# A change to a kernel

A Trainium2 kernel in raw Bass. Each change is traced through the code before it is run; then its result is given, and at the end why.

## The inputs

From the reference program:

~~~python
D_MODEL = 1024
BATCH = 1
SEQ = 256
DEPTH = 2
EPS = 1e-6
ROPE_THETA = 10000.0
D_FF = 2816
CONV_K = 4
BLOCK = 128
D_MIX = 2 * D_MODEL
SSD_WIDTH = D_MIX // 2
SSD_HEAD_DIM = 64
SSD_HEADS = SSD_WIDTH // SSD_HEAD_DIM
SSD_GROUPS = 2
SSD_STATE = 128
SSD_CONV_DIM = SSD_WIDTH + 2 * SSD_GROUPS * SSD_STATE
SSD_CHUNK = 128
ML_WIDTH = D_MIX - SSD_WIDTH
ML_HEADS = 4
ML_V_DIM = ML_WIDTH // ML_HEADS
ML_QK_DIM = ML_V_DIM // 2
ML_CHUNK = 128
HY_SPLITS = (SSD_WIDTH, SSD_CONV_DIM, SSD_HEADS, ML_HEADS * ML_QK_DIM, ML_HEADS * ML_QK_DIM,
             ML_WIDTH, ML_WIDTH, ML_HEADS, ML_HEADS)
HY_IN = sum(HY_SPLITS)
ATT_HEAD_DIM = 64
ATT_HEADS = D_MODEL // ATT_HEAD_DIM
IDX_HEADS = ATT_HEADS // 2
IDX_DIM = ATT_HEAD_DIM
TOPK_MAX = 256
SA_SPLITS = (ATT_HEADS * ATT_HEAD_DIM, ATT_HEAD_DIM, ATT_HEAD_DIM, IDX_HEADS * IDX_DIM, IDX_DIM, IDX_HEADS)
SA_IN = sum(SA_SPLITS)
N_EVEN = (DEPTH + 1) // 2
N_ODD = DEPTH // 2
GRID_W = 64
NA_HEADS = 8
NA_HEAD_DIM = 64
def setup_inputs(seed=0):
    out = dict(first_inputs(seed))
    for name, value in second_inputs(seed + 1).items():
        if name != "x":
            out[name + "_2"] = value
    return out
def setup_inputs(seed=0):
    import zlib
    import numpy as np
    out = dict(_drawn_inputs(seed))
    spreads = {}
    factors = {'hy_conv_b': 2.89,
     'hy_d_skip': 3.611,
     'hy_igate_bias': 64.0,
     'hy_mlstm_norm': 3.438,
     'sa_q_norm': 8.0,
     'sa_k_norm': 8.0,
     'na_q_norm_2': 8.0,
     'na_k_norm_2': 8.0,
     'na_rpb_2': 5.971,
     'gla_gf_up_2': 2.669,
     'gla_gf_bias_2': 22.546,
     'gla_gb_bias_2': 43.04,
     'gla_out_norm_2': 3.886,
     'mla_cq_norm_2': 8.0,
     'mla_ckv_norm_2': 8.0,
     'mla_q_norm_2': 8.0,
     'mla_k_norm_2': 8.0,
     'ffn2_norm_2': 2.696,
     'gla_gb_up_2': 8.0}
    for name, (base, spread) in spreads.items():
        noise = np.random.default_rng([zlib.crc32(name.encode()), seed]).standard_normal(out[name].shape)
        drawn = base * np.exp(spread * noise) if base else spread * noise
        out[name] = __import__('jax').numpy.asarray(drawn.astype(out[name].dtype))
    for name, factor in factors.items():
        out[name] = (out[name] * factor).astype(out[name].dtype)
    return out
~~~

## The kernel

This version passes the check below. Parts that the changes do not touch are left out, as marked.

~~~python
from contextlib import ExitStack
import concourse.bass as bass
import numpy as np
from concourse import mybir
F32 = mybir.dt.float32
F32R = mybir.dt.float32r
BF16 = mybir.dt.bfloat16
I32 = mybir.dt.int32
ALU = mybir.AluOpType
ACT = mybir.ActivationFunctionType
AX = mybir.AxisListType
P = 128
S = 256
TT = S // P
D = 1024
KD = D // P
FF = 2816
# ... lines 18 to 21 left out
SLOTS = 4
LEAD = 3
SLOT = 2048
COLS = 256
CHUNKS = FF // COLS
FF_K = FF // P
DOWN_KS = ((0, 8), (8, 16), (16, FF_K))
# ... lines 29 to 51 left out
SA_TILES = (4, 5, 6, 0, 1, 2, 3)
SA_W = [min(COLS, SA_IN - i * COLS) for i in SA_TILES]
# ... lines 54 to 77 left out
C_ID, C_CAUS_T, C_INV = 0, 128, 256
# ... lines 79 to 83 left out
FFN_PIECES = [SLOT] * FFN_UP + [COLS * (k1 - k0) for _ in range(4) for k0, k1 in DOWN_KS]
MIXER_PIECES = [[SLOT] * (6 + 4 + 12 + 8), [KD * w for w in SA_W] + [SLOT] * 4]
MIXER_PIECES += [[(k1 - k0) * 2 * Z_HALF for k0, k1 in Z_FIRST_KS] + [SLOT] * 2 + [2 * MLA_H * MLA_QK] + [SLOT] * 11
                 + [SLOT] * (3 * (4 + 2) + 4)] * 2
STAGES = 3 * len(MIXER_PIECES)
# ... lines 89 to 102 left out
    for at, m in ((C_LE, i <= j), (C_GT, i > j), (C_GE, i >= j), (C_LT, i < j)):
# ... lines 104 to 114 left out
        self.at = {}
    def __call__(self, sem, n=1):
        self.at[sem.name] = self.at.get(sem.name, 0) + n
# ... lines 118 to 132 left out
        self.see, self.banks, self.piece = Tally(), Banks(), 0
    def link(self, ins):
        ins.then_inc(self.step, 1)
        self.e.wait_ge(self.step, self.see(self.step))
# ... lines 137 to 139 left out
def two_blocks(nc, A, out):
    with ExitStack() as ctx:
        def sb(name, shape, dt=F32, where=ctx):
            return where.enter_context(nc.sbuf_tensor(name, shape, dt))
        def sem(name):
            return ctx.enter_context(nc.semaphore(name))
        xT = sb("xT", [P, KD, S])
        hT = sb("hT", [P, 2, KD, S], F32R)
        with ExitStack() as m:
            raw = sb("raw", [P, SLOTS, SLOT], where=m)
        part_lo = sb("part_lo", [P, SLOTS, SLOT], F32R)
        part_hi = sb("part_hi", [P, SLOTS, SLOT], F32R)
# ... lines 152 to 178 left out
        down_rows = silu_gate[:, 1, :].rearrange("p (f s) -> p f s", f=2)
        square_rows = squares[:, :].rearrange("p (b f s) -> p b f s", b=4, f=2)
        stat = sb("stat", [P, 4, 32])
        x_tok = squares[:, :].rearrange("p (a d) -> p a d", a=TT)
        gdec = sb("gdec", [P, 2, 2, 4])
        heads4 = sb("heads4", [ML_H, 1])
        acc = ctx.enter_context(nc.psum_tensor("acc", [P, 4, 512], F32))
        bank = ctx.enter_context(nc.psum_tensor("bank", [P, 4, 512], F32))
# ... lines 187 to 194 left out
        with ExitStack() as m:
            ff = sb("ff", [P, 2, FF_K, S], F32R, where=m)
# ... lines 197 to 288 left out
        raw_in = [sem(f"raw_in{i}") for i in range(SLOTS)]
# ... lines 290 to 293 left out
        piece_done = sem("piece_done")
# ... lines 295 to 309 left out
        gl_flip, gl_flipped = sem("gl_flip_full"), sem("gl_flip_taken")
        na_src, mla_src, c_squares, c_roots = sem("na_src"), sem("mla_src"), sem("c_squares"), sem("c_roots")
        gl_in, gl_log, gl_decays = sem("gl_in"), sem("gl_log"), sem("gl_decays")
        gla_ke, gla_qk, gla_state, go_ready, gr_ready = (
            sem("gla_ke"), sem("gla_qk"), sem("gla_state"), sem("go_ready"), sem("gr_ready"))
        gt_free, mla_max, mla_norm = sem("gt_free"), sem("mla_max"), sem("mla_norm")
        bias_in = sem("na_bias_in")
# ... lines 317 to 322 stand in the diff
        down_low, down_added, first_full, first_ready = (
            sem("down_low_rows"), sem("down_added"), sem("last_pair_first_full"), sem("last_pair_first_ready"))
        out_full = sem("out_full")
        acc_full, acc_taken = sem("acc_full"), sem("acc_taken")
        x_ready, hT_hi, hT_ready = sem("x_ready"), sem("hT_hi"), sem("hT_ready")
        x_squares, sums_ready, sums_full = sem("x_squares"), sem("sums_ready"), sem("sums_full")
# ... lines 329 to 339 left out
        x_token = sem("x_token")
# ... lines 341 to 346 left out
        steps = {n: sem(f"{n}_step") for n in ("pe", "act", "dve", "pool", "sp")}
        ident = const[:, C_ID:C_ID + P]
# ... lines 349 to 376 left out
        def load(t, src):
# ... lines 378 to 381 left out
            dst = raw[:, n % SLOTS, 0:k * src.shape[2]].rearrange("p (k c) -> p k c", k=k)
            t.e.dma_start(dst, src).then_inc(raw_in[n % SLOTS], 16)
# ... lines 384 to 391 left out
        def split_hi(t, n):
            if n < len(PIECES):
                size = PIECES[n]
                t.e.wait_ge(raw_in[n % SLOTS], 16 * (n // SLOTS + 1))
                t.e.activation(part_hi[:, n % SLOTS, 0:size], raw[:, n % SLOTS, 0:size], ACT.Copy).then_inc(hi_ready, 1)
        def split_lo(t, n):
            if n < len(PIECES):
                size = PIECES[n]
                t.e.wait_ge(hi_ready, n + 1)
                t.e.tensor_tensor(part_lo[:, n % SLOTS, 0:size], raw[:, n % SLOTS, 0:size],
                                  part_hi[:, n % SLOTS, 0:size].bitcast(F32), ALU.subtract).then_inc(lo_ready, 1)
# ... lines 403 to 408 left out
        def through(t):
            return SLOTS + t.piece
        def arrived(t):
# ... lines 412 to 414 left out
            return n % SLOTS
        def slot_cols(s, part, w=COLS):
            return parts[part][:, s, 0:KD * w].rearrange("p (k c) -> p k c", k=KD)
# ... lines 418 to 435 left out
        def ffn_sync(t, wg, wu, wd):
# ... lines 437 to 447 left out
            for b in range(4):
                for k0, k1 in DOWN_KS:
                    load(t, down[:, k0:k1, b * COLS:(b + 1) * COLS])
        def up_banks(c, which):
            return (acc if c % 2 else bank)[:, 2 * which:2 * which + 2, :]
        def high_of(banks):
            return banks[:, :, 0:S]
        def low_of(banks):
            return banks[:, :, S:2 * S]
        def down_banks(b):
# ... lines 458 to 473 stand in the diff
            def narrow(f, ks):
                for k in ks:
                    if f == 0:
                        hi_k(k)
                    pe.matmul(up_banks(0, 0)[:, f, 0:S], slot_cols(s, 1)[:, k, f * P:(f + 1) * P], hT[:, 0, k, :],
                              start=(k == 0), stop=False, skip_group_check=True)
            def both(f, ks):
                for k in ks:
                    if f == 0:
                        both_k(k)
                    mm = pe.matmul(up_banks(0, 0)[:, f, :].rearrange("p (h s) -> p h s", h=2),
                                   slot_cols(s, 0)[:, k, f * P:(f + 1) * P], hT[:, :, k, :], start=False,
                                   stop=(k == KD - 1), skip_group_check=True)
                return mm
            for f in range(2):
                narrow(f, range(0, KD - 2))
                both(f, range(0, KD - 2))
            for k in (KD - 2, KD - 1):
                for f in range(2):
                    narrow(f, (k,))
# ... lines 494 to 496 left out
        def ffn_up_opening(t, hi_k, both_k):
            pe = t.e
            for g in range(2):
                ks = range(g * KD // 2, (g + 1) * KD // 2)
# ... lines 501 to 504 left out
                for f in range(2):
                    for k in ks:
                        if f == 0:
                            hi_k(k)
                        pe.matmul(up_banks(0, 0)[:, f, 0:S], slot_cols(0, 1)[:, k, f * P:(f + 1) * P], hT[:, 0, k, :],
                                  start=(k == 0), stop=False, skip_group_check=True)
                for k in ks:
                    both_k(k)
                    for f in range(2):
                        mm = pe.matmul(up_banks(0, 0)[:, f, :].rearrange("p (h s) -> p h s", h=2),
                                       slot_cols(0, 0)[:, k, f * P:(f + 1) * P], hT[:, :, k, :], start=False,
                                       stop=(k == KD - 1), skip_group_check=True)
            mm.then_inc(piece_done, 1)
        def down_tile(pe, rows_hl, moving, d, first, last, passes=PASSES):
            for g, w in passes:
                mm = pe.matmul(acc[:, d // 2, (d % 2) * S:(d % 2 + 1) * S], rows_hl(w)[:, d * P:(d + 1) * P], moving(g),
# ... lines 521 to 538 stand in the diff
            all_taken(t)
            if k == 0:
                ffn_up_opening(t, *hT_waits(t))
            else:
                ffn_up_first(t, arrived(t), *hT_waits(t))
            ffn_up(t, 0, arrived(t), 1, between=lambda: root_col_tensor(t, acc[:, 3, :]))
            done = CHUNKS * k
            for c in range(1, CHUNKS):
                for which in range(2):
                    s = arrived(t)
                    if c == 1 and which == 0:
                        pe.wait_ge(acc_taken, 4 * t.acc_uses)
                    if c == 1 and which == 1:
# ... lines 552 to 555 left out
                    if c > 1:
                        pe.wait_ge(up_out if which else gate_out, done + c - 1)
                    if c == 2 and which == 1:
                        pe.wait_ge(root_row_ready, t.roots)
                    ffn_up(t, c, s, which)
            last_of_acc, last_of_bank = done + CHUNKS - 1, done + CHUNKS
            room = ((gate_out, last_of_acc), (gate_out, last_of_bank), (up_out, last_of_bank), (up_out, last_of_acc))
            for b in range(4):
                for j, (k0, k1) in enumerate(DOWN_KS):
                    s = arrived(t)
                    if j == 0:
                        pe.wait_ge(*room[b])
# ... lines 568 to 584 stand in the diff
            for c in range(CHUNKS):
                n = CHUNKS * k + c
                v = silu_gate[:, c % 2, :]
                act.wait_ge(piece_done, SLOTS + p + 2 * c + 1)
                if c:
                    act.wait_ge(gate_out, n)
                else:
                    act.wait_ge(sums_ready, 3 * (k // 2) + 2 * (k % 2) + 1)
                act.activation(low_rows[:, 0, :, :], low_of(up_banks(c, 0)), ACT.Copy).then_inc(gate_low, 1)
# ... lines 594 to 597 left out
                act.wait_ge(piece_done, SLOTS + p + 2 * c + 2)
                if c:
                    act.wait_ge(up_out, n)
                act.activation(low_rows[:, 1, :, :], low_of(up_banks(c, 1)), ACT.Copy).then_inc(up_low, 1)
# ... lines 602 to 612 left out
                act.activation(ff[:, 0, 2 * c:2 * c + 2, :], v.rearrange("p (f s) -> p f s", f=2), ACT.Copy)\
# ... lines 614 to 616 left out
        def ffn_down_scalar(t, at):
            act = t.e
            def high(k):
                act.activation(hT[:, 0, k, :], xT[:, k, :], ACT.Copy, scale=gain[:, at + k:at + k + 1]).then_inc(hT_hi, 1)
            def low_out(f0, f1):
                act.activation(down_rows[:, f0:f1, :], low_of(down_banks(b))[:, f0:f1, :], ACT.Copy).then_inc(down_low, 1)
            for b in range(4):
                next_hi(t)
                next_hi(t)
                if at is None and b:
                    x_out_scalar(t, b - 1)
                if b < 3:
                    act.wait_ge(piece_done, SLOTS + t.piece + 1)
                    low_out(0, 2)
                    next_hi(t)
                    act.wait_ge(x_ready, t.see(x_ready))
                    if at is not None:
# ... lines 634 to 646 stand in the diff
                if at is not None:
                    act.activation(square_rows[:, b, :, :], xT[:, 2 * b:2 * b + 2, :], ACT.Square).then_inc(x_squares, 1)
            next_hi(t)
# ... lines 650 to 658 stand in the diff
            for c in range(CHUNKS):
                n = CHUNKS * k + c
                v = silu_gate[:, c % 2, :].rearrange("p (f s) -> p f s", f=2)
                dve.wait_ge(piece_done, SLOTS + p + 2 * c + 1)
                dve.wait_ge(gate_low, n + 1)
                dve.tensor_tensor(v, high_of(up_banks(c, 0)), low_rows[:, 0, :, :], ALU.add).then_inc(gate_out, 1)
# ... lines 665 to 671 left out
                dve.wait_ge(piece_done, SLOTS + p + 2 * c + 2)
                dve.wait_ge(up_low, n + 1)
                dve.tensor_tensor(up_rows, high_of(up_banks(c, 1)), low_rows[:, 1, :, :], ALU.add).then_inc(up_out, 1)
# ... lines 675 to 687 left out
                dve.tensor_tensor(ff[:, 1, 2 * c:2 * c + 2, :], v, ff[:, 0, 2 * c:2 * c + 2, :].bitcast(F32), ALU.subtract)\
# ... lines 689 to 691 left out
        def ffn_down_vector(t, at):
            dve = t.e
            def added(k0, k1, sig):
                v, f0, f1 = xT[:, k0:k1, :], k0 % 2, k0 % 2 + k1 - k0
                dve.wait_ge(down_low, t.see(down_low))
                dve.scalar_tensor_tensor(v, high_of(down_banks(b))[:, f0:f1, :], 0.5, v, ALU.mult, ALU.add)\
                    .then_inc(down_added, 1)
                dve.wait_ge(down_added, t.see(down_added))
                dve.scalar_tensor_tensor(v, down_rows[:, f0:f1, :], 0.5, v, ALU.mult, ALU.add).then_inc(sig, 1)
                dve.wait_ge(sig, t.see(sig))
            def low(k):
                dve.wait_ge(hT_hi, t.see(hT_hi))
                dve.scalar_tensor_tensor(hT[:, 1, k, :], xT[:, k, :], gain[:, at + k:at + k + 1],
                                         hT[:, 0, k, :].bitcast(F32), ALU.mult, ALU.subtract).then_inc(hT_ready, 1)
            for b in range(4):
                next_lo(t)
                next_lo(t)
                if b < 3:
                    dve.wait_ge(piece_done, SLOTS + t.piece + 1)
                    added(2 * b, 2 * b + 2, x_ready)
                    next_lo(t)
                    if at is not None:
# ... lines 714 to 726 stand in the diff
                    if b:
                        t.link(dve.tensor_tensor(square_rows[:, 0, :, :], square_rows[:, 0, :, :], square_rows[:, b, :, :],
                                                 ALU.add))
            if at is not None:
                dve.tensor_tensor(sums[:, :], squares[:, 0:S], squares[:, S:2 * S], ALU.add).then_inc(sums_ready, 1)
            next_lo(t)
# ... lines 733 to 745 left out
        def root_row_tensor(t, out):
            pe = t.e
            pe.wait_ge(root_col_ready, t.see(root_col_ready))
            for a in range(TT):
                mm = pe.matmul(out[:, a * P:(a + 1) * P], root_col[:, a:a + 1].to_broadcast([P, P]), ident,
# ... lines 751 to 753 left out
        def pre_scalar(t, at):
            act = t.e
            for b in range(4):
                act.wait_ge(x_ready, t.see(x_ready))
                for k in (2 * b, 2 * b + 1):
                    act.activation(hT[:, 0, k, :], xT[:, k, :], ACT.Copy, scale=gain[:, at + k:at + k + 1])\
                        .then_inc(hT_hi, 1)
            act.activation(squares[:, :], xT[:, :, :].rearrange("p k s -> p (k s)"), ACT.Square).then_inc(x_squares, 1)
# ... lines 762 to 768 left out
        def acc_filled(t, b, all_told=False):
            if b < 3 or all_told:
                t.e.wait_ge(acc_full, t.see(acc_full))
            else:
                t.e.wait_ge(piece_done, SLOTS + t.piece + 2)
        def add_vector(t, b, scale):
            dve = t.e
            acc_filled(t, b, scale is None)
            v = xT[:, 2 * b:2 * b + 2, :]
            if scale is None:
# ... lines 779 to 781 left out
            ins.then_inc(x_ready, 1)
            dve.wait_ge(x_ready, t.see(x_ready))
            dve.sem_inc(acc_taken, 1)
            t.see(acc_taken)
        def pre_vector(t, at, scale):
# ... lines 787 to 789 left out
            def low(b):
                dve.wait_ge(hT_hi, t.see(hT_hi, 2))
                for k in (2 * b, 2 * b + 1):
                    dve.scalar_tensor_tensor(hT[:, 1, k, :], xT[:, k, :], gain[:, at + k:at + k + 1],
                                             hT[:, 0, k, :].bitcast(F32), ALU.mult, ALU.subtract).then_inc(hT_ready, 1)
# ... lines 795 to 868 left out
        def flip_tensor(t, src, n, rows_out=P, order=None):
            pe, out = t.e, []
            pe.wait_ge(flip_src, t.see(flip_src))
            for k0 in range(0, n, 2):
                b = claim(t)
                out.append((taken[b], t.banks.uses[b]))
                for k in range(k0, min(k0 + 2, n)):
                    for a in range(TT):
                        o = (k - k0) * S + a * P
                        mm = pe.transpose(bank[0:rows_out, b, o:o + P], src(k, a), ident if order is None else order)
                mm.then_inc(full[b], 1)
            return out
        def flip_out(t, dst, n, scale, rows_out, mine):
            for k0 in range(0, n, 2):
# ... lines 883 to 886 left out
                ks = range(k0, min(k0 + 2, n))
                if not callable(scale):
                    parts = [(dst[0:rows_out, k0:k0 + len(ks), :],
                              bank[0:rows_out, b, 0:len(ks) * S].rearrange("p (k s) -> p k s", s=S), scale)]
                else:
                    parts = [(dst[0:rows_out, k, :], bank[0:rows_out, b, (k - k0) * S:(k - k0 + 1) * S], scale(k))
                             for k in ks]
                for o, i, g in parts:
                    if mine == 0:
                        ins = t.e.activation(o, i, ACT.Copy, scale=1.0 if g is None else g)
                    else:
                        ins = t.e.tensor_scalar(o, i, 1.0 if g is None else g, None, ALU.mult)
# ... lines 899 to 916 left out
        def split_flip_scalar(t, dst, n, scale=None):
            for k0 in range(0, n, 2):
                b = filled(t)
                if scale is None:
# ... lines 921 to 925 left out
        def split_flip_vector(t, dst, n, scale=None, signal=True):
            if signal:
                t.e.sem_inc(flip_src, 1)
            for k0 in range(0, n, 2):
                b = filled(t)
                t.e.wait_ge(flip_hi, t.see(flip_hi))
                if scale is None:
# ... lines 933 to 939 left out
        def project_tensor(t, widths, feature_major=False, h_waits=None, root=False):
            pe = t.e
            for i, w in enumerate(widths):
                s = arrived(t)
                b = claim(t, by_piece=True)
                def product(a, k, p, q, first, last, both=False):
                    if feature_major:
                        return pe.matmul(bank[:, b, a * S:(a + 1) * S], slot_cols(s, q)[:, k, a * P:(a + 1) * P],
                                         hT[:, p, k, :], start=first, stop=last)
                    return pe.matmul(bank[:, b, a * COLS:a * COLS + w], hT[:, p, k, a * P:(a + 1) * P],
                                     slot_cols(s, q, w)[:, k, :], start=first, stop=last, skip_group_check=both)
                if h_waits:
                    for ks in (range(KD - 1), range(KD - 1, KD)):
                        for a in range(2):
                            for k in ks:
# ... lines 955 to 958 left out
                            for k in ks:
# ... lines 960 to 982 left out
        def pair_tensor(t, pair, g, s=None, parts=range(TT)):
            pe = t.e
            if s is None:
                s = arrived(t)
            for a in parts:
                for k in range(4):
                    for p, q in PASSES:
                        mm = pe.matmul(bank_of(pair[a]), hT[:, p, 4 * g + k, a * P:(a + 1) * P],
# ... lines 991 to 996 left out
        def pair_scalar(t, pair, dst, done, func=ACT.Copy, scale=root_col):
            for a in range(TT):
                if a == 0:
                    t.e.wait_ge(full[pair[0]], t.banks.filled[pair[0]])
                else:
                    t.e.wait_ge(piece_done, SLOTS + done)
# ... lines 1003 to 1070 left out
        def out_piece(t, actT, k0, first=False, last=False):
            pe = t.e
            s = arrived(t)
            for d in range(KD):
                for k in (k0, k0 + 1):
                    mm = down_tile(pe, lambda w: slot_rows(s, w)[:, k - k0, :], lambda g: actT[:, g, k, :], d,
                                   first and k == k0, last and k != k0)
# ... lines 1078 to 1080 left out
        def hybrid_tensor(t):
# ... lines 1082 to 1087 left out
            def gates(ks, passes):
                for k in ks:
                    for p, q in passes:
                        (low_k if q else hi_k)(k)
                        mm = pe.matmul(bank[0:GATES, b, 0:S], w_gates_s[:, p, k, :], hT[:, q, k, :],
# ... lines 1093 to 1109 left out
            for h in range(2):
                pe.wait_ge(hy_xs, h + 1)
                for c in range(TT):
                    b = claim(t)
                    for k in range(4):
                        mm = pe.transpose(bank[:, b, k * P:(k + 1) * P], conv[:, 4 * h + k, c * P:(c + 1) * P], ident)
                    mm.then_inc(full[b], 1)
            b = claim(t)
            for g in range(SSD_G):
                mm = pe.transpose(bank[:, b, g * P:(g + 1) * P], conv[:, 8 + g, 0:P], ident)
# ... lines 1120 to 1131 left out
            def spread(n, h):
                b = claim(t)
                for j in range(2):
                    pe.matmul(bank[:, b, j * S:(j + 1) * S], picks[:, h + j:h + j + 1].to_broadcast([P, P]),
                              split_rows[:, n, :], start=(j == 0), stop=False, skip_group_check=True)
                pe.matmul(bank_of(b).rearrange("p (k n) -> p k n", k=4), hy_ident[:, :], masks, start=False, stop=True,
                          skip_group_check=True).then_inc(full[b], 1)
# ... lines 1139 to 1192 left out
            for h in range(ML_H):
                mm = pe.transpose(bank[:, b, h * P:(h + 1) * P], mk[:, h, 0:P], ident)
# ... lines 1195 to 1266 left out
        def hybrid_scalar(t):
# ... lines 1268 to 1293 left out
            def v_out(dst):
                b = t.banks.take(by_piece=True)
                act.wait_ge(piece_done, SLOTS + t.piece + 1)
# ... lines 1297 to 1407 left out
        def hybrid_vector(t):
# ... lines 1409 to 1423 left out
            def xbc_out(i, b, piece):
                dve.wait_ge(piece_done, SLOTS + piece)
# ... lines 1426 to 1437 left out
            first = []
# ... lines 1439 to 1563 left out
            k1 = qk_bank()
# ... lines 1565 to 1815 left out
        def head_views(ap, at, heads, d=64):
# ... lines 1817 to 1831 left out
        def sparse_scalar(t):
            act = t.e
            tiles = [sa[:, :, i * COLS:i * COLS + w] for i, w in zip(SA_TILES, SA_W)]
# ... lines 1835 to 1837 left out
            def out_of(j, b=None):
# ... lines 1839 to 1841 left out
                act.wait_ge(piece_done, SLOTS + n0 + j + 1)
# ... lines 1843 to 1863 left out
            first = out_of(3)
# ... lines 1865 to 1867 left out
            act.wait_ge(*first)
# ... lines 1869 to 1877 left out
            squares_of(tiles[4], 4).then_inc(squares_ready, 1)
# ... lines 1879 to 1893 left out
            squares_of(tiles[5], 0).then_inc(sa_late_squares, 1)
# ... lines 1895 to 1914 left out
            for j in range(1, SA_H // 2 + 2):
# ... lines 1916 to 1919 left out
                if j == 1:
                    act.wait_ge(*last)
                    squares_of(tiles[6], 4).then_inc(sa_late_squares, 1)
# ... lines 1923 to 1925 left out
                if j > 1:
                    act.wait_ge(sa_value, j - 1)
                    act.activation(hT[:, 0, j - 2, :], bank[:, value_bank, 0:S], ACT.Copy).then_inc(sa_out_hi, 1)
# ... lines 1929 to 1942 left out
        def sparse_vector(t):
# ... lines 1944 to 1997 left out
            first = head_views(sa, 0, 8)
# ... lines 1999 to 2135 left out
        def branch_tensor(t, k0, second_half=None):
# ... lines 2137 to 2201 left out
        def na_tensor(t, l, pair):
# ... lines 2203 to 2234 left out
            for i in range(NA_H + 3):
# ... lines 2236 to 2246 left out
                if i >= 4 and i % 2 == 0:
# ... lines 2248 to 2251 left out
                    for st in range(TT):
                        for h in (h0, h0 + 1):
                            r = lo(h)
                            mm = pe.matmul(acc[r:r + 64, 3, 0:S], z[:, st, Z_NV + h * 64:Z_NV + (h + 1) * 64],
                                           soft_pT[:, h % 2, st * S:(st + 1) * S], start=(st == 0), stop=(st == TT - 1),
                                           skip_group_check=True)
# ... lines 2258 to 2462 left out
        def gla_vector(t, l):
# ... lines 2464 to 2466 left out
            for d in range(2):
# ... lines 2468 to 2470 left out
                for n in range(3):
                    c = n if d == 0 else 3 - n
                    for j in range(2):
                        o = (2 * j + n // 2) * P
                        added = bank[:, of_half[c % 2], o:o + P]
# ... lines 2476 to 2515 left out
        def mla_tensor(t, l, go_made):
# ... lines 2517 to 2530 left out
            for i in range(MLA_H + 3):
                if i < MLA_H and i % 2 == 0:
# ... lines 2533 to 2539 left out
                    for a in range(TT):
                        for h, b in zip((i, i + 1), pair):
                            r = 64 * (h % 2)
                            mm = pe.matmul(bank[:, b, a * S:(a + 1) * S], lqrT[r:r + 64, h // 2, a * P:(a + 1) * P],
                                           lkrT[r:r + 64, h // 2, :], start=False, stop=True, skip_group_check=True)
# ... lines 2545 to 2548 left out
                if 0 <= h < MLA_H:
                    pe.wait_ge(mla_norm, MLA_H * l + h + 1)
                    b = claim(t)
                    for st in range(TT):
                        for a in range(TT):
                            o = st * S + a * P
                            mm = pe.transpose(bank[:, b, o:o + P], soft[:, h % 3, a, st * P:(st + 1) * P], ident)
# ... lines 2556 to 2570 left out
        def mla_scalar(t, l):
            act = t.e
            pair = None
            def fill(i):
# ... lines 2575 to 2579 left out
                elif i < 5:
# ... lines 2581 to 2654 left out
        def triple_tensor(t, l):
# ... lines 2656 to 2659 left out
            first = [claim(t, by_piece=(j == 3)) for j in range(4)]
            for n, (k0, k1) in enumerate(Z_FIRST_KS):
                s = arrived(t)
                for j, b in enumerate(first):
                    a, c = j // 2, j % 2 * Z_HALF
                    for k in range(k0, k1):
                        for p, q in PASSES:
                            if j == 0:
                                (low_k if p else hi_k)(k)
                            mm = pe.matmul(bank[:, b, 0:Z_HALF], hT[:, p, k, a * P:(a + 1) * P],
                                           slot_part(s, q, k1 - k0, 2 * Z_HALF)[:, k - k0, c:c + Z_HALF],
                                           start=(k == 0 and p + q == 0), stop=(k == KD - 1 and p == 1))
                    if k1 == KD and j < 3:
# ... lines 2673 to 2679 left out
            for b in first:
# ... lines 2681 to 2684 left out
            for d in range(2):
                for a in range(TT):
                    mm = pe.transpose(acc[0:16, 1, d * S + a * P:d * S + (a + 1) * P],
                                      z[:, a, Z_GL + 16 * d:Z_GL + 16 * d + 16], ident)
# ... lines 2689 to 2697 left out
            for i, n in enumerate((3, 4)):
# ... lines 2699 to 2736 left out
            def flip_mix(half):
                pe.wait_ge(mix_ready, t.see(mix_ready))
                for k0 in (4 * half, 4 * half + 2):
                    b = claim(t)
                    for k in (k0, k0 + 1):
                        for a in range(TT):
                            mm = pe.transpose(bank[:, b, (k - k0) * S + a * P:(k - k0) * S + (a + 1) * P],
                                              mix[:, a, k * P:(k + 1) * P], ident)
                    mm.then_inc(full[b], 1)
                    banks.append(evicted(t, b))
            def out_tile(s, d, k, passes=PASSES):
                return down_tile(pe, lambda w: slot_rows(s, w)[:, k % 2, :], lambda g: hT[:, g, k, :], d, k == 0,
# ... lines 2749 to 2778 left out
        def triple_scalar(t, l):
            act = t.e
            first = [t.banks.take(by_piece=(j == 3)) for j in range(4)]
# ... lines 2782 to 2784 left out
            for j, b in enumerate(first):
# ... lines 2786 to 2788 left out
                else:
                    act.wait_ge(piece_done, SLOTS + t.piece + 1)
                act.activation(z[:, a, o:o + Z_HALF], bank[:, b, 0:Z_HALF], ACT.Copy, scale=root_col[:, a:a + 1])\
                    .then_inc(taken[b], 1)
            for b in first:
# ... lines 2794 to 2812 left out
            for i, n in enumerate((3, 4)):
# ... lines 2814 to 2873 left out
            for k0 in range(0, KD, 2):
# ... lines 2875 to 2877 left out
                act.activation(hT[:, 0, k0:k0 + 2, :], halves(b), ACT.Copy, scale=0.5).then_inc(mix_hi, 1)
# ... lines 2879 to 2882 left out
        def triple_vector(t, l):
# ... lines 2884 to 2908 left out
            for at, table in zip((R_MQ, R_MK), tables):
                lo, hi = (rows[:, at + P + n:at + P + n + 32].unsqueeze(1).to_broadcast([P, TT, 32]) for n in (0, 32))
                for n, (c, g) in enumerate(((cos, lo), (sin, hi), (sin, lo), (cos, hi))):
# ... lines 2912 to 2936 left out
            def turn(lo, hi, table, out_lo, out_hi, tmp):
                for n, v in enumerate((lo, hi, lo, hi)):
# ... lines 2939 to 2989 left out
            for k0 in range(0, KD, 2):
# ... lines 2991 to 2995 left out
                dve.scalar_tensor_tensor(hT[:, 1, k0:k0 + 2, :], halves(b), 0.5, hT[:, 0, k0:k0 + 2, :].bitcast(F32),
# ... lines 2997 to 3019 left out
        def setup_vector(t):
# ... lines 3021 to 3024 left out
            dve.tensor_copy(hy_ident[:, :], ident)
# ... lines 3026 to 3047 left out
        def _(sp):
            t = Thread(sp, steps["sp"])
            for half in range(2):
                c = slice(half * 512, (half + 1) * 512)
                sp.dma_start(x_tok[:, :, c], A["x"][0].rearrange("(a p) d -> p a d", p=P)[:, :, c]).then_inc(x_in[half], 16)
            for n in range(4):
# ... lines 3054 to 3064 stand in the diff
            smalls.append((dst, src))
        at = 0
        for name in ("ffn_norm", "mix_norm", "ffn1_norm_2", "mix_norm_2", "ffn2_norm_2"):
            v = A[name].rearrange("l i (k p) -> (l i k) p", p=P) if len(A[name].shape) == 3 else \
                A[name].rearrange("l (k p) -> (l k) p", p=P)
            small(gain_rows[at:at + v.shape[0], 0, :], v)
            at += v.shape[0]
        at = 0
# ... lines 3073 to 3101 left out
        def _(act):
            t = Thread(act, steps["act"])
            act.dma_start(ident, A["constants"][:, 0:P]).then_inc(ident_in, 16)
# ... lines 3105 to 3108 left out
            for b in range(4):
                act.wait_ge(x_ready, t.see(x_ready))
                for k in (2 * b, 2 * b + 1):
                    act.activation(hT[:, 0, k, :], xT[:, k, :], ACT.Copy, scale=gain[:, k:k + 1]).then_inc(hT_hi, 1)
# ... lines 3113 to 3115 left out
            act.activation(squares[:, :], xT[:, :, :].rearrange("p k s -> p (k s)"), ACT.Square).then_inc(x_squares, 1)
# ... lines 3117 to 3125 left out
        def _(pool):
# ... lines 3127 to 3134 left out
            pool.wait_ge(piece_done, SLOTS + len(FFN_PIECES) + len(MIXER_PIECES[0]) - 7)
# ... lines 3136 to 3138 left out
            def layer_rows(l):
                for d, v in enumerate((A["gla_gf_bias_2"], A["gla_gb_bias_2"])):
# ... lines 3141 to 3143 left out
                for d, v in enumerate((A["gla_gf_up_2"], A["gla_gb_up_2"])):
# ... lines 3145 to 3147 left out
            def pieces_through(n):
                return SLOTS + sum(len(FFN_PIECES) + len(m) for m in MIXER_PIECES[:n + 1]) + n * len(FFN_PIECES)
# ... lines 3150 to 3186 left out
        def _(dve):
# ... lines 3188 to 3199 left out
            def low_part(k):
                if k % 2 == 0:
                    dve.wait_ge(hT_hi, t.see(hT_hi, 2))
                dve.scalar_tensor_tensor(hT[:, 1, k, :], xT[:, k, :], gain[:, k:k + 1], hT[:, 0, k, :].bitcast(F32),
# ... lines 3204 to 3229 left out
        def _(pe):
            t = Thread(pe, steps["pe"])
            t.acc_uses = t.roots = 0
            pe.sem_inc(piece_done, SLOTS)
            pe.wait_ge(setup_v, 1)
            pe.wait_ge(ident_in, 16)
            for c in range(4):
# ... lines 3237 to 3243 left out
                for k in (2 * c, 2 * c + 1):
                    for a in range(TT):
                        mm = pe.transpose(acc[:, c, (k % 2) * S + a * P:(k % 2) * S + (a + 1) * P],
                                          x_tok[:, a, k * P:(k + 1) * P], ident)
# ... lines 3248 to 3276 left out
~~~

## The check

Each version is built for the chip and then run in the instruction-level simulator with its race detector on. The run must end, and the outputs must be finite and agree with the reference within bounds. A version can fail by a data race, a semaphore race, a deadlock, NaN or inf, wrong values, a read of memory that it has not written, or a refusal by the build. The simulator fills memory that was never written with NaN and refuses most reads of bytes that still belong to an earlier tile.

## Change 1, to the kernel above

~~~diff
--- before.py
+++ after.py
@@ -317,6 +317,7 @@
         bias_ready = sem("na_bias_ready")
         bias_room = sem("na_bias_room")
         out_done = sem("out_done")
+        low_full = sem("low_full")
         setup_v, setup_a = sem("setup_vector"), sem("setup_scalar")
         silu_ready, gate_made, gated_hi, gated_ready = sem("silu_ready"), sem("gate_made"), sem("gated_hi"), sem("gated_ready")
         gate_low, up_low, up_scaled = sem("gate_low_rows"), sem("up_low_rows"), sem("up_scaled")
@@ -458,16 +459,29 @@
             return (acc, bank, bank, acc)[b][:, (0, 0, 2, 2)[b]:(2, 2, 4, 4)[b], :]
         def ffn_up(t, c, s, which, between=None):
             pe = t.e
-            for f in range(2):
-                b = up_banks(c, which)[:, f, :]
-                for k in range(KD):
-                    pe.matmul(b.rearrange("p (h s) -> p h s", h=2), slot_cols(s, 0)[:, k, f * P:(f + 1) * P],
-                              hT[:, :, k, :], start=(k == 0), stop=False, skip_group_check=True)
-                for k in range(KD):
-                    mm = pe.matmul(b[:, 0:S], slot_cols(s, 1)[:, k, f * P:(f + 1) * P], hT[:, 0, k, :],
-                                   start=False, stop=(k == KD - 1), skip_group_check=True)
-                if between and f == 0:
+            tiles = up_banks(c, which)
+            narrow_first = which == 0
+            def wide(first):
+                for f in range(2):
+                    for k in range(KD):
+                        mm = pe.matmul(tiles[:, f, :].rearrange("p (h s) -> p h s", h=2),
+                                       slot_cols(s, 0)[:, k, f * P:(f + 1) * P], hT[:, :, k, :], start=(first and k == 0),
+                                       stop=(not first and k == KD - 1), skip_group_check=True)
+                return mm
+            def narrow(first):
+                for f in range(2):
+                    for k in range(KD):
+                        mm = pe.matmul(tiles[:, f, 0:S], slot_cols(s, 1)[:, k, f * P:(f + 1) * P], hT[:, 0, k, :],
+                                       start=(first and k == 0), stop=(not first and k == KD - 1), skip_group_check=True)
+                return mm
+            if narrow_first:
+                narrow(True)
+                mm = wide(False)
+            else:
+                wide(True)
+                if between:
                     between()
+                mm = narrow(False)
             mm.then_inc(piece_done, 1)
         def ffn_up_first(t, s, hi_k, both_k):
             pe = t.e
@@ -521,18 +535,33 @@
                                start=(first and d % 2 == 0 and g + w == 0), stop=(last and g == 1),
                                skip_group_check=True)
             return mm
-        def ffn_down(t, k, b, s, ks, on_first=None):
+        def ffn_down(t, b, s, k0, k1, split_end):
             pe = t.e
-            for f in range(2):
-                out = down_banks(b)[:, f, :]
-                for i in ks:
-                    pe.matmul(out.rearrange("p (h s) -> p h s", h=2), slot_cols(s, 0)[:, i - ks.start, f * P:(f + 1) * P],
-                              ff[:, :, i, :], start=(i == 0), stop=False, skip_group_check=True)
-                for i in ks:
-                    mm = pe.matmul(out[:, 0:S], slot_cols(s, 1)[:, i - ks.start, f * P:(f + 1) * P], ff[:, 0, i, :],
-                                   start=False, stop=(i == FF_K - 1), skip_group_check=True)
-                if on_first and f == 0:
-                    on_first(mm)
+            tiles = down_banks(b)
+            narrow_first = (3 * b + k0 // 8) % 2 == 0
+            def wide(first):
+                for f in range(2):
+                    for k in range(k0, k1):
+                        mm = pe.matmul(tiles[:, f, :].rearrange("p (h s) -> p h s", h=2),
+                                       slot_cols(s, 0)[:, k - k0, f * P:(f + 1) * P], ff[:, :, k, :],
+                                       start=(first and k == 0), stop=(not first and k == FF_K - 1), skip_group_check=True)
+                    if split_end:
+                        mm.then_inc(low_full, 1)
+                return mm
+            def narrow(first):
+                for f in range(2):
+                    for k in range(k0, k1):
+                        mm = pe.matmul(tiles[:, f, 0:S], slot_cols(s, 1)[:, k - k0, f * P:(f + 1) * P], ff[:, 0, k, :],
+                                       start=(first and k == 0), stop=(not first and k == FF_K - 1), skip_group_check=True)
+                    if split_end and f == 0:
+                        mm.then_inc(first_full, 1)
+                return mm
+            if narrow_first:
+                narrow(True)
+                mm = wide(False)
+            else:
+                wide(True)
+                mm = narrow(False)
             mm.then_inc(piece_done, 1)
         def ffn_tensor(t, k):
             pe = t.e
@@ -568,17 +597,21 @@
                     if b == 0:
                         pe.wait_ge(gated_ready, done + (k1 + 1) // 2)
                     split_end = b == 3 and j == len(DOWN_KS) - 1
-                    ffn_down(t, k, b, s, range(k0, k1), (lambda mm: mm.then_inc(first_full, 1)) if split_end else None)
+                    ffn_down(t, b, s, k0, k1, split_end)
                     if k == 7 and b and j == 0:
                         out_flip_tensor(t, b - 1)
         def out_flip_tensor(t, b):
             pe = t.e
-            pe.wait_ge(x_ready, 4 * STAGES + b + 1)
-            for a in range(TT):
-                for k in range(2):
+            for k in range(2):
+                if b == 3 and k == 0:
+                    pe.wait_ge(first_ready, STAGES + 1)
+                else:
+                    pe.wait_ge(x_ready, 4 * STAGES + b + 1)
+                for a in range(TT):
                     mm = pe.transpose(down_banks(b)[:, 0, a * S + k * P:a * S + (k + 1) * P],
                                       xT[:, 2 * b + k, a * P:(a + 1) * P], ident)
-            mm.then_inc(out_full, 1)
+                if b == 3 or k:
+                    mm.then_inc(out_full, 1)
         def ffn_scalar(t, k):
             act = t.e
             p = t.piece
@@ -634,13 +667,12 @@
                         high(2 * b)
                         high(2 * b + 1)
                 else:
-                    act.wait_ge(first_full, t.see(first_full))
-                    low_out(0, 1)
+                    for f in range(2):
+                        act.wait_ge(low_full, t.see(low_full))
+                        low_out(f, f + 1)
+                    act.wait_ge(first_ready, t.see(first_ready))
                     if at is not None:
-                        act.wait_ge(first_ready, t.see(first_ready))
                         high(2 * b)
-                    act.wait_ge(piece_done, SLOTS + t.piece + 1)
-                    low_out(1, 2)
                     act.wait_ge(x_ready, t.see(x_ready))
                     if at is not None:
                         high(2 * b + 1)
@@ -650,9 +682,10 @@
             if at is None:
                 x_out_scalar(t, 3)
         def x_out_scalar(t, b):
-            t.e.wait_ge(out_full, b + 1)
-            t.e.activation(x_tok[:, :, b * S:(b + 1) * S], down_banks(b)[:, 0, :].rearrange("p (a c) -> p a c", a=TT),
-                           ACT.Copy).then_inc(x_token, 1)
+            tiles = down_banks(b)[:, 0, :].rearrange("p (a c) -> p a c", a=TT)
+            for c, w in ((0, P), (P, P)) if b == 3 else ((0, S),):
+                t.e.wait_ge(out_full, b + 1 + c // P)
+                t.e.activation(x_tok[:, :, b * S + c:b * S + c + w], tiles[:, :, c:c + w], ACT.Copy).then_inc(x_token, 1)
         def ffn_vector(t, k):
             dve = t.e
             p = t.piece
@@ -714,13 +747,20 @@
                         low(2 * b)
                         low(2 * b + 1)
                 else:
-                    dve.wait_ge(first_full, t.see(first_full))
-                    added(2 * b, 2 * b + 1, first_ready)
+                    for f in range(2):
+                        dve.wait_ge(down_low, t.see(down_low))
+                        t.link(dve.scalar_tensor_tensor(xT[:, 2 * b + f, :], down_rows[:, f, :], 0.5, xT[:, 2 * b + f, :],
+                                                        ALU.mult, ALU.add))
+                    for f, sig in enumerate((first_ready, x_ready)):
+                        if f == 0:
+                            dve.wait_ge(first_full, t.see(first_full))
+                        else:
+                            dve.wait_ge(piece_done, SLOTS + t.piece + 1)
+                        dve.scalar_tensor_tensor(xT[:, 2 * b + f, :], high_of(down_banks(b))[:, f, :], 0.5,
+                                                 xT[:, 2 * b + f, :], ALU.mult, ALU.add).then_inc(sig, 1)
+                        dve.wait_ge(sig, t.see(sig))
                     if at is not None:
                         low(2 * b)
-                    dve.wait_ge(piece_done, SLOTS + t.piece + 1)
-                    added(2 * b + 1, 2 * b + 2, x_ready)
-                    if at is not None:
                         low(2 * b + 1)
                 if at is not None:
                     dve.wait_ge(x_squares, t.see(x_squares))
@@ -3054,11 +3094,11 @@
                 ffn_sync(t, *FFNS[2 * n][:3])
                 MIXERS[n][1](t, *MIXERS[n][5])
                 ffn_sync(t, *FFNS[2 * n + 1][:3])
-            for b in range(4):
-                sp.wait_ge(x_token, b + 1)
-                sp.dma_start(out[0].rearrange("(a p) d -> p a d", p=P)[:, :, b * S:(b + 1) * S],
-                             x_tok[:, :, b * S:(b + 1) * S]).then_inc(out_done, 16)
-            sp.wait_ge(out_done, 64)
+            for n, (c, w) in enumerate(((0, S), (S, S), (2 * S, S), (3 * S, P), (3 * S + P, P))):
+                sp.wait_ge(x_token, n + 1)
+                sp.dma_start(out[0].rearrange("(a p) d -> p a d", p=P)[:, :, c:c + w],
+                             x_tok[:, :, c:c + w]).then_inc(out_done, 16)
+            sp.wait_ge(out_done, 80)
         SA_LATER, LAYER_LATER = 3, 6
         smalls = []
         def small(dst, src):
~~~

### Trace

1. The diff in order.
- New semaphore `low_full`.
- `ffn_up`: narrow products (high columns, part 1) and wide products (all 512 columns, part 0) are grouped across both `f`; gate runs narrow first, up runs wide first, and `between` moves between the two.
- `ffn_down`: same grouping by piece parity; in the last piece `low_full` +1 per `f`, `first_full` +1 on narrow `f == 0`.
- `ffn_tensor`: call signature.
- `out_flip_tensor`: `k` outermost; b=3, k=0 waits `first_ready` at `STAGES + 1`; `out_full` twice for b=3.
- `ffn_down_scalar`: b=3 low copies wait `low_full`; `first_ready` is awaited also when `at is None`.
- `x_out_scalar`: two column halves for b=3.
- `ffn_down_vector`: b=3 adds the low rows first, then the high columns.
- SP: five output DMAs, `out_done` 80.

2. `ffn_up` accumulation. Each `tiles[:, f, :]` is 512 fp32, one 2 KiB bank. Gate: narrow k=0 has start, which clears the whole bank's bits and writes columns 0..255. The wide k=0 product without start then adds on 0..255 and overwrites 256..511, whose bits are clear, and k=1..7 add everywhere. Up: wide k=0 starts and the rest add. The Trainium skill's PSUM page states that per-column behaviour. Values hold.

3. `between` runs for c=0, which=1, writing `acc[:, 3, :]`; chunk 0 uses `bank`, tiles 2 and 3. The open groups are in other banks, so its start clears nothing of theirs.

4. `ffn_down` parity. b=0: j=0,1,2 gives 0,1,2, so narrow, wide, narrow first. b=1: 3,4,5. b=2: 6,7,8. b=3: 9,10,11. A start needs `first and k == 0`, met only in j=0, once per bank. For b=0 it is the narrow one and the low half's bits are clear; for b=1 it is the wide one. Pieces j=1,2 never start. With FF_K=22 the last piece covers k=16..21, index 0..5 in the slot. Correct sums.

5. The last piece (b=3, j=2, value 11) is wide first: `low_full` +1 after wide f=0 and f=1, `first_full` +1 after narrow f=0, `piece_done` +1 after narrow f=1. ACT sees `low_full` twice per FFN, DVE sees `first_full` once. ACT no longer waits on `first_full`, so its tally there is not needed.

6. Are ACT's low reads kept apart from PE's later writes? `down_banks(3)` is `acc[:, 2:4]`. After `low_full` 1 of the stage, ACT reads acc bank 2, columns 256..511. PE runs wide f=1 on bank 3 and then narrow f=0 on bank 2, columns 0..255, with no wait on ACT. Bytes are disjoint, but the bank and all quadrants are the same. The second low copy reads bank 3 while narrow f=1 may reach it. The PSUM page calls a TensorE write beside a ScalarE read of one bank and quadrant a collision even for disjoint columns. In time, wide f=1 (six 512-column products) and narrow f=0 (six 256-column ones) would usually cover the copies; nothing orders them. This is an open hazard, and whether it is reported depends on whether the detector keys by bank or by bytes.

7. DVE at b=3: `down_low` is tallied twice, matching two `low_out` calls. Low of f=0 is added into `xT[:, 6, :]`, then f=1 into `xT[:, 7, :]`, each closed by `t.link`. Then high f=0 after `first_full`, signalling `first_ready`, and high f=1 after `piece_done`, signalling `x_ready`. PLACEHOLDER `down_added` drops from 5 to 3 increments per stage and its tally drops alike. `low_out` for b=3 overwrites `down_rows` only after ACT saw `x_ready` of b=2, which follows DVE's read.

8. ACT then waits `first_ready`, runs `high(6)`, waits `x_ready`, runs `high(7)`; DVE's `low(6)` waits `hT_hi` after `x_ready`. No cycle here: DVE needs nothing from ACT between the two signals.

9. Output counts. `out_full`: b=0,1,2 once each at k=1, b=3 twice, total 5. ACT waits 1, 2, 3, then `b + 1 + c // P` = 4 and 5. `x_token` reaches 5; SP waits 1..5; 5 × 16 = 80. Columns 0..255, 256..511, 512..767, 768..895, 896..1023 cover D=1024.

10. The absolute waits in `out_flip_tensor`. `MIXER_PIECES` has 2 entries plus 2, so 4, and `STAGES` = 12. SP's loop `for n in range(4)` issues two FFNs and one mixer: 8 FFNs + 4 mixers = 12 stages. `x_ready` gets 4 initially and 4 per stage; before the final FFN it is 4 + 44 = 48 = `4 * STAGES`, and for b=3 it becomes 52. That wait is right.

11. Does `first_ready` reach `STAGES + 1` = 13? Its printed increment is in `ffn_down_vector`, b=3: once per FFN. `k == 7` marks the last FFN, so the value is 7 before it and 8 after its first half. In mixers, `add_vector` computes both tiles of a pair at once and signals `ins.then_inc(x_ready, 1)`; no half-pair signal exists there. `pre_scalar` and the opening ACT loop wait only `x_ready`.

12. Could unseen lines raise it by five? The old ACT code waited `first_ready` at `t.see(first_ready)`, one tally per FFN where `at` is not None; extra increments in mixers would make those waits pass early unless matching tallies were hidden too. The name `last_pair_first_ready` also fits only the FFN ending. The left-out lines cannot be read, but the printed ones give a maximum of 8.

13. Consequence. The call for b=3 lies in left-out lines, but `x_out_scalar(t, 3)` waits `out_full` 4, which only it supplies. PE stops at `first_ready >= 13` with 8. `out_full` stays 3, ACT stops in `x_out_scalar`, `x_token` stays 3, and SP waits for 4 for ever.

14. The split flip also has PE transposing k=1 into acc bank 2 while ACT may copy the k=0 columns from it, the same kind of hazard as step 6, though step 13 halts before it.

15. Ranking. The count 8 against 13 blocks on every schedule. The bank sharing of step 6 occurs earlier in the run but has disjoint bytes and a time margin, so it counts only under bank-wide race tracking. The forecast is a deadlock at the last output flip, with a bank conflict as the alternative.

Verdict before the run: it deadlocks (chance of passing: 6 in 100).

### Result

The version failed with a data race.

~~~text
PsumBankConflict: PSUM bank conflict (core 0): Activation READ(acc) and the earlier PE WRITE(acc) both use PSUM bank 2, partitions 0-31, and nothing orders them: the earlier instruction is PE instruction #1073 and engine Activation is only synchronized with PE instructions through #1061.
Prior Instruction I-9607 :  PE Matmult out=[dt.float32@acc_set+1024:[[2048, 128], [1, 256]]] in=[dt.float32r@ff_set+5376:[[11264, 128], [1, 256]], dt.float32r@part_lo_set+3328:[[8192, 128], [1, 128]]] start_tensor_calc=False stop_tensor_calc=True tile_size=(128, 128) tile_position=(0, 0)  update:S[last_pair_first_full]++1
Current Instruction I-1079 : ACT Activation wait:S[low_full]>=1 out=[dt.float32@silu_gate_set+512:[[1024, 128], [1, 256]]] in=[dt.float32@acc_set+1280:[[2048, 128], [1, 256]], 0, 1, 0] func=ActivationFunctionType.Copy  update:S[down_low_rows]++1
~~~

## Trying a fix

Step 6 found it: Activation's `low_full` copy (I-1079) reads bank 2 beside PE #1073, narrow f=0, while ordered only through #1061. Narrow products need a `down_low` wait per bank. Step 14's flip needs separate banks; step 11's count needs 8, replacing 13.

~~~diff
--- before.py
+++ after.py
@@ -536,5 +536,5 @@
                                skip_group_check=True)
             return mm
-        def ffn_down(t, b, s, k0, k1, split_end):
+        def ffn_down(t, n, b, s, k0, k1, split_end):
             pe = t.e
             tiles = down_banks(b)
@@ -551,4 +551,6 @@
             def narrow(first):
                 for f in range(2):
+                    if split_end:
+                        pe.wait_ge(down_low, 5 * n + 4 + f)
                     for k in range(k0, k1):
                         mm = pe.matmul(tiles[:, f, 0:S], slot_cols(s, 1)[:, k - k0, f * P:(f + 1) * P], ff[:, 0, k, :],
@@ -598,5 +600,5 @@
                         pe.wait_ge(gated_ready, done + (k1 + 1) // 2)
                     split_end = b == 3 and j == len(DOWN_KS) - 1
-                    ffn_down(t, b, s, k0, k1, split_end)
+                    ffn_down(t, k, b, s, k0, k1, split_end)
                     if k == 7 and b and j == 0:
                         out_flip_tensor(t, b - 1)
@@ -605,9 +607,9 @@
             for k in range(2):
                 if b == 3 and k == 0:
-                    pe.wait_ge(first_ready, STAGES + 1)
+                    pe.wait_ge(first_ready, 2 * len(MIXER_PIECES))
                 else:
                     pe.wait_ge(x_ready, 4 * STAGES + b + 1)
                 for a in range(TT):
-                    mm = pe.transpose(down_banks(b)[:, 0, a * S + k * P:a * S + (k + 1) * P],
+                    mm = pe.transpose(down_banks(b)[:, k if b == 3 else 0, a * S + k * P:a * S + (k + 1) * P],
                                       xT[:, 2 * b + k, a * P:(a + 1) * P], ident)
                 if b == 3 or k:
@@ -683,6 +685,6 @@
                 x_out_scalar(t, 3)
         def x_out_scalar(t, b):
-            tiles = down_banks(b)[:, 0, :].rearrange("p (a c) -> p a c", a=TT)
             for c, w in ((0, P), (P, P)) if b == 3 else ((0, S),):
+                tiles = down_banks(b)[:, c // P, :].rearrange("p (a c) -> p a c", a=TT)
                 t.e.wait_ge(out_full, b + 1 + c // P)
                 t.e.activation(x_tok[:, :, b * S + c:b * S + c + w], tiles[:, :, c:c + w], ACT.Copy).then_inc(x_token, 1)
~~~

Each FFN gives `down_low` five increments, so `5 * n + 4 + f` holds each narrow group until its bank's low copy ends; the copies need only the wide groups, so no cycle forms. The last flip's halves occupy banks 2 and 3, the second after `x_ready`. The risk is an increment of `down_low` or `first_ready` in left-out lines, which would upset the absolute counts; the printed tallies make that unlikely. Chance of passing: 84 in 100.

The patched version passed the check.

The pass confirms that the `down_low` waits cure the bank conflict, at the cost of holding each last narrow group behind ACT's copy of its bank; the patched version was not run on a chip. `first_ready` at 8 is reached without a reported race, though the absolute counts assume no increments in left-out lines. No run tested the flip's bank split or the old count of 13 alone.

## Why change 1 failed

The deciding rule is in the Trainium skill's PSUM page: guard by bank × quadrant, since even disjoint columns collide. Before the change `first_full` followed both halves of bank 2 and `piece_done` both halves of bank 3, so no later product of the piece met ACT's copy. A chip is exposed too: ACT may reach its copy late, behind its `next_hi` work, and an overlap raises `PSUM_COLLISION`, and the colliding read mostly returns wrong data.

The trace in hindsight. Step 6 found the exact pair, but step 15 ranked it below the deadlock of step 13. Its reason, that the sharing "counts only under bank-wide race tracking", does not hold for a chip. Step 6 left it as an "open hazard" because the detector might key by bytes and because the products "would usually cover the copies". No line bounds ACT's delay, and the page it cited says to guard by bank.

The printed `low_full` increment before the narrow products into the same bank, with no wait of PE on ACT's copy between them, was enough to see the fault. It is met in the first FFN's down projection, long before the final flip.

The deadlock of steps 11 to 13 was not run. The printed increments give 8 against `STAGES + 1` = 13, so the fault is likely real; the patched version's pass with a wait at 8 agrees with that count. Step 14's hazard was not reached in the failing run, and the patched version removes it by using two banks.

To carry over. When a change signals a reader after part of a PSUM bank is finished, check that every later TensorE write to that bank in the reader's 32-partition quadrants is ordered after the read, even at other columns. Rank such an unordered pair by when it is first met, without crediting a time margin.
